# Two modulated transformer layers with mixed attention, feed-forward and key-selected experts

A Trainium2 kernel in raw Bass, and a series of changes to it. Each change is traced through the code, then its result is given.

The kernel runs three transformer layers over 256 token rows held in `X`, with one instruction stream each on the tensor, scalar, vector and sync engines. The sync engine streams weight chunks into a three-slot `ring`, and from the fourth on each load waits for the release of the chunk three places earlier. The tensor engine claims the eight PSUM banks in turn through `claim`, which waits on a `drained` semaphore, and signals finished tiles on a `filled` semaphore; the scalar and vector engines drain them. Each norm squares on the scalar engine in `root`, scales on the vector engine in `scale`, and, except for `end1` and `end2`, is transposed by the tensor engine for the next product. The modulation vectors are summed by `modulation_sum` into `acc_ada`, folded over partitions by `fold`, and stored in `MOD` by `modulation_put`, interleaved with the feed-forward loops.

## The inputs

The reference program's inputs, by name, type and shape:

~~~text
x: float32 [1, 256, 1024]
mem: float32 [1, 256, 1024]
norm_mix: float32 [1, 1024]
w_in: float32 [1, 1024, 1956]
q_norm: float32 [1, 256]
w_uq: float32 [1, 256, 384]
kv_norm: float32 [1, 128]
w_ukv: float32 [1, 128, 768]
f_bias: float32 [1, 4]
rel_bias: float32 [1, 4, 192]
out_norm: float32 [1, 1024]
w_o: float32 [1, 1024, 1024]
norm_cross: float32 [1, 1024]
norm_mem: float32 [1, 1024]
w_cq: float32 [1, 1024, 512]
w_ckv: float32 [1, 1024, 1024]
w_co: float32 [1, 512, 1024]
norm_ffn: float32 [1, 1024]
w_gu: float32 [1, 1024, 5632]
w_down: float32 [1, 2816, 1024]
final_norm: float32 [1024]
c_2: float32 [1, 1024]
positions_2: int32 [1, 256]
ada_w_2: float32 [2, 1024, 6144]
ada_b_2: float32 [2, 6144]
norm_mix_2: float32 [2, 1024]
norm_ffn_2: float32 [2, 1024]
ev_w_in_2: float32 [1, 1024, 1536]
ev_g_v_2: float32 [1, 512]
ev_w_s_2: float32 [1, 4, 128, 128]
ev_b_s_2: float32 [1, 4, 128]
ev_w_pool_2: float32 [1, 4, 128, 128]
ev_pool_scale_2: float32 [1, 512]
ev_w_out_2: float32 [1, 1024, 1024]
od_w_in_2: float32 [1, 1024, 3072]
od_lam_q1_2: float32 [1, 64]
od_lam_k1_2: float32 [1, 64]
od_lam_q2_2: float32 [1, 64]
od_lam_k2_2: float32 [1, 64]
od_g_sub_2: float32 [1, 128]
od_w_out_2: float32 [1, 1024, 1024]
peer_w_q_2: float32 [2, 1024, 8, 256]
peer_sub_keys_2: float32 [2, 8, 2, 128, 128]
peer_u_2: float32 [2, 16384, 1024]
peer_v_2: float32 [2, 16384, 1024]
final_norm_2: float32 [1024]
~~~

## The kernel

This version passes the check below. Parts that the changes do not touch are left out, as marked.

~~~python
from contextlib import ExitStack
import numpy as np
import concourse.bass as bass
from concourse import mybir
P = 128
D = 1024
KT = D // P
T = 256
NB = T // P
EPS = 1e-6
NEG = -1e30
MLA_H, NOPE, ROPE, MLA_V = 4, 64, 32, 128
QK = NOPE + ROPE
FFN = 2816
FT = FFN // P
HEADS8, TOPK, NKEYS = 8, 16, 128
SETS = 2 * HEADS8
TILES = NKEYS
SUB = 2.0 ** -40
SUB_MAX = 2.0 ** 26
SUM_MAX = 3.4028234663852886e38 * SUB * SUB
LAM_INIT = 0.8 - 0.6 * float(np.exp(-0.3))
WINDOWS = (2, 4, 8, 16)
F32 = mybir.dt.float32
I32 = mybir.dt.int32
U32 = mybir.dt.uint32
ALU = mybir.AluOpType
ACT = mybir.ActivationFunctionType
AX = mybir.AxisListType.X
SLOTS = 3
SLOT = 4096
UV_SLOTS = 4
UV = 2 * D
GROUP = 4
COLS = {}
# ... lines 36 to 42 left out
NCOLS = _at
# ... lines 44 to 53 left out
STREAM = _plan()
WIN = (0, 416, 928, 1188, 1700, 1956)
SIZE = {("mla",): 2 * 384 + 768, ("evs",): 1024, ("down", 5): 2048, ("keys", 0): 2048, ("keys", 1): 2048}
SIZE |= {("win", i): KT * (WIN[i + 1] - WIN[i]) for i in range(5)}
BEFORE_EXPERTS = {("keys", 0): 0, ("keys", 1): 1}
def program(nc, d, out, probes=None, upto=99):
    ctx = ExitStack()
    with ctx:
        def sb(name, n, dt=F32):
            return ctx.enter_context(nc.sbuf_tensor(name, [P, n], dt))
        sems = {}
        def sem(name):
            if name not in sems:
                sems[name] = ctx.enter_context(nc.semaphore(name))
            return sems[name]
        X = sb("X", NB * D)[:, :].rearrange("p (b n) -> p b n", b=NB)
        HN = sb("HN", NB * D)[:, :].rearrange("p (b n) -> p b n", b=NB)
        hn_flat = HN.rearrange("p b n -> p (b n)")
        HT = sb("HT", KT * T)[:, :].rearrange("p (k t) -> p k t", k=KT)
# ... lines 73 to 76 left out
        MOD = sb("MOD", 96)
# ... lines 78 to 83 left out
        ps = ctx.enter_context(nc.psum_tensor("ps", [P, 8, 512], F32))
        def col(name, i=0, n=None):
            a, w = COLS[name]
            return cols[:, a + i:a + i + (w if n is None else n)]
        class Region:
            def __init__(self, at=0):
                self.at = at
            def take(self, n, dt=None):
                a = arena[:, self.at:self.at + n]
                self.at += n
                assert self.at <= T * NKEYS, self.at
                return a if dt is None else a.bitcast(dt)
        def r3(a, n):
            return a.rearrange("p (a b) -> p a b", a=n)
# ... lines 98 to 116 left out
        rtmp = r3(one.take(4 * 64), 4)
        flb = one.take(2 * 4 * T).rearrange("p (b h k) -> p b h k", b=2, h=4)
        nfl = one.take(2 * 4 * P).rearrange("p (b h k) -> p b h k", b=2, h=4)
        ymix = r3(one.take(2 * D), NB)
        s_buf = one.take(2 * D).rearrange("p (u m k) -> p u m k", u=2, m=4)
        p_buf = one.take(2 * D).rearrange("p (u m k) -> p u m k", u=2, m=4)
        pt_buf = one.take(2 * D).rearrange("p (u m a q) -> p u m a q", u=2, m=4, a=2)
        mem_t = r3(one.take(KT * T), KT)
        mem = r3(one.take(2 * D), NB)
        acc_ada = r3(mem.rearrange("p b n -> p (b n)")[:, 0:1024], 2)
        cross_k = r3(one.take(4 * T), 4)
        cross_v = r3(one.take(2 * 512), NB)
        cross_q, cross_t = fqk, mq_t
        cross_o = r3(cqk.rearrange("p a b -> p (a b)"), NB)
        ffn = Region(start_reuse)
        act_t = r3(ffn.take(FT * T), FT)
        silu_g = r3(ffn.take(2 * 512), 2)
        diag_f = ffn.take(D)
        two = Region()
# ... lines 136 to 180 left out
        gates = arena[:, :].rearrange("p (t i) -> p t i", i=NKEYS)
        ones = sb("ones", P)[:, :]
        eps = small[:, 0:1]
        unit = small[:, 1:2]
        fz = r3(small[:, 2:34], 4).rearrange("p a (b h) -> p a b h", b=2)
        mx = r3(small[:, 34:42], 2)
        sums = r3(small[:, 42:50], 2)
        rinv = r3(small[:, 50:58], 2)
        coef = small[:, 58:62]
        lam2 = small[:, 62:64]
        wcoef = r3(stat[:, 228:236], 2)
        posf = stat[:, 236:238]
        cact = sb("cact", 8)
        def norm(src, dst, segs, junk=None):
            return dict(src=src, dst=dst, segs=segs, junk=junk or dst)
        whole = [(0, D)]
        NORMS = {
            "mix": norm(lambda b: X[:, b, :], lambda b: HN[:, b, :], whole),
            "mem": norm(lambda b: mem[:, b, :], lambda b: mem[:, b, :], whole,
                        lambda b: mem_t.rearrange("p k t -> p (k t)")[:, b * D:(b + 1) * D]),
            "lat": norm(lambda b: pa[:, b, 0:384], lambda b: lat_n[:, b, :], [(0, 256), (256, 384)]),
            "y": norm(lambda b: ymix[:, b, :], lambda b: HN[:, b, :], [(0, 512), (512, 768), (768, 1024)]),
            "cross": norm(lambda b: X[:, b, :], lambda b: HN[:, b, :], whole),
            "ffn": norm(lambda b: X[:, b, :], lambda b: HN[:, b, :], whole),
            "end1": norm(lambda b: X[:, b, :], lambda b: HN[:, b, :], whole),
            "mix_0": norm(lambda b: X[:, b, :], lambda b: HN[:, b, :], whole),
            "peer_0": norm(lambda b: X[:, b, :], lambda b: HN[:, b, :], whole),
            "mix_1": norm(lambda b: X[:, b, :], lambda b: HN[:, b, :], whole),
            "sub": norm(lambda b: do[:, b, :], lambda b: HN[:, b, :], [(128 * h, 128 * h + 128) for h in range(8)]),
            "peer_1": norm(lambda b: X[:, b, :], lambda b: HN[:, b, :], whole),
            "end2": norm(lambda b: X[:, b, :], lambda b: HN[:, b, :], whole),
        }
        at = 0
        for k, (name, n) in enumerate(NORMS.items()):
            n["no"], n["col"] = k, at
            at += 2 * len(n["segs"])
        assert at <= 76, at
        ss, rms, rstd = stat[:, 0:76], stat[:, 76:152], stat[:, 152:228]
        PAIRED = (0, 2, 1, 3)
        def unit_of(kind, b, g=0):
            u = dict(kind=kind, b=b)
            if kind == "mla":
                u["qk"] = [[(mq_t[0:QK, h, b * P:(b + 1) * P], mk_t[0:QK, h, :])] for h in range(4)]
                u["v"] = lambda kb, h: mkv[:, kb, h * 192 + 64:(h + 1) * 192]
                u["scale"], u["dv"], u["mask"] = float(QK) ** -0.5, 128, chunked
                u["out"] = ymix[:, b, 0:512]
            elif kind == "fox":
                u["qk"] = []
                for h in PAIRED:
                    q = slice(64 * (h % 2), 64 * (h % 2) + 64)
                    pairs = [(fqk[q, h // 2, b * P:(b + 1) * P], fqk[q, 2 + h // 2, :])]
                    for s in range(NB):
                        pairs.append((tri[:, s, b * P:(b + 1) * P], flb[:, s, h, :]))
                        pairs.append((nfl[:, s, h, :], tri[:, s, :]))
                    u["qk"].append(pairs)
                u["v"] = lambda kb, m: pc[:, kb, PAIRED[m] * 64:(PAIRED[m] + 1) * 64]
                u["scale"], u["dv"], u["mask"] = 0.125, 64, causal
                u["out"] = ymix[:, b, 512:768]
            elif kind == "chk":
                u["qk"] = []
                for h in PAIRED:
                    q = slice(64 * (h % 2), 64 * (h % 2) + 64)
                    u["qk"].append([(cqk[q, h // 2, b * P:(b + 1) * P], cqk[q, 2 + h // 2, :])])
                u["v"] = lambda kb, m: pe_[:, kb, PAIRED[m] * 64:(PAIRED[m] + 1) * 64]
                u["scale"], u["dv"], u["mask"] = 0.125, 64, "rel"
                u["out"] = ymix[:, b, 768:1024]
            elif kind == "cross":
                u["qk"] = [[(cross_q[:, h, b * P:(b + 1) * P], cross_k[:, h, :])] for h in range(4)]
                u["v"] = lambda kb, h: cross_v[:, kb, h * P:(h + 1) * P]
                u["scale"], u["dv"], u["mask"] = float(P) ** -0.5, 128, None
                u["out"] = cross_o[:, b, :]
            else:
                u["qk"] = []
                for i in range(4):
                    h, q = 2 * g + i % 2, slice(64 * (i // 2), 64 * (i // 2) + 64)
                    u["qk"].append([(dq_t[q, h, b * P:(b + 1) * P], dk_t[q, h, :])])
                u["v"] = lambda kb, i: proj[:, kb, 2048 + (2 * g + i % 2) * P:2048 + (2 * g + i % 2 + 1) * P]
                u["scale"], u["dv"], u["mask"] = 0.125, 128, causal_3
                u["out"] = do[:, b, 2 * g * P:(2 * g + 2) * P]
            return u
        ATT = {"self": [unit_of(k, b) for k in ("mla", "fox", "chk") for b in range(NB)],
# ... lines 262 to 273 left out
        def weights(name):
            s = chunk_no[name] % SLOTS
            return ring[:, s * SLOT:s * SLOT + SIZE.get(name, SLOT)]
        def wait_weights(eng, name):
            i = chunk_no[name]
            eng.wait_ge(sem(f"arrived{i % SLOTS}"), 16 * (i // SLOTS + 1))
        def tile(name):
            return ps[:, tile_no[name] % 8, :]
        def wait_tile(eng, name):
            i = tile_no[name]
            eng.wait_ge(sem(f"filled{i % 8}"), i // 8 + 1)
            return tile(name)
        def drained(ins, name):
            ins.then_inc(sem(f"drained{tile_no[name] % 8}"), 1)
# ... lines 288 to 292 left out
        NG = T // GROUP
        block = ctx.enter_context(nc.Block())
        @block.tensor
        def _(pe):
            def claim(name):
                i = len(tile_no)
                tile_no[name] = i
                if i >= 8:
                    pe.wait_ge(sem(f"drained{i % 8}"), i // 8)
                return ps[:, i % 8, :]
            def publish(ins, name):
                ins.then_inc(sem(f"filled{tile_no[name] % 8}"), 1)
                return sem(f"filled{tile_no[name] % 8}"), tile_no[name] // 8 + 1
            def rows(chunk, name, src, w, n, nk=KT):
                for b in range(NB):
                    t = claim((name, b))
                    for k in range(nk):
                        mm = pe.matmul(t[:, 0:n], src[:, k, b * P:(b + 1) * P], w[:, k, :],
                                       start=(k == 0), stop=(k == nk - 1))
                    released[chunk] = publish(mm, (name, b))
            def turned(chunk, name, src, w, n):
                for i in range(n // 256):
# ... lines 315 to 319 left out
                    released[chunk] = publish(mm, (name, i))
            def turn(norm, nk=KT, src=None, waits=True):
                n = NORMS[norm]
                pe.wait_ge(sem("normed"), n["no"] + 1)
                for b in range(NB):
                    for i in range(0, nk, 4):
# ... lines 326 to 328 left out
                        publish(mm, (norm, b, i))
            def turn_heads(name, src, width, heads):
                for b in range(NB):
                    for i in range(0, heads, 4):
# ... lines 333 to 362 left out
            def attention(units):
                scores(units[0])
                for i, u in enumerate(units):
                    if i + 1 < len(units):
                        scores(units[i + 1])
                    turn_probs(u)
                    values(u)
            def fold(l, j):
                i = 12 * l + j
                pe.wait_ge(sem("ada_summed"), i + 1)
                t = claim(("ada", l, j))
                for c in range(4):
                    mm = pe.matmul(t[:, c:c + 1], acc_ada[:, i % 2, c * P:(c + 1) * P], ones[:, 0:1], start=True, stop=True)
                publish(mm, ("ada", l, j))
            ada_left = [(l, j) for l in range(2) for j in range(12)]
            def next_fold():
                fold(*ada_left.pop(0))
            def spread(name, diag, n=8):
                pe.wait_ge(sem("diag"), SPREADS[name] + 1)
                for i in range(0, n, 4):
                    t = claim(("spread", name, i))
                    for k in range(i, i + 4):
                        mm = pe.matmul(t[:, (k - i) * P:(k - i + 1) * P], ones, diag[:, k * P:(k + 1) * P], start=True, stop=True)
                    publish(mm, ("spread", name, i))
            pe.wait_ge(sem("consts"), 48)
# ... lines 388 to 404 left out
            for half in range(2):
                for b in range(NB):
# ... lines 407 to 409 left out
                    released[("mla",)] = publish(mm, ("mkv", half, b))
            pe.wait_ge(sem("h_ready"), H_READY["mem"])
            wait_weights(pe, ("ck",))
            turned(("ck",), "ck", mem_t, r3(weights(("ck",)), KT), 512)
# ... lines 414 to 459 left out
            for c in range(6):
                name = ("down", c)
                wait_weights(pe, name)
                nk = 4 if c < 5 else 2
                w = r3(weights(name), nk)
                for k in range(nk):
                    kt = 4 * c + k
                    for b in range(NB):
                        for half in range(2):
                            mm = pe.matmul(down[2 * b + half], act_t[:, kt, b * P:(b + 1) * P], w[:, k, half * 512:(half + 1) * 512],
                                           start=(kt == 0), stop=(kt == FT - 1))
                            if kt == FT - 1:
                                released[name] = publish(mm, ("down", b, half))
                if c < 5:
                    mm.then_inc(sem("down_read"), 1)
                    released[name] = (sem("down_read"), c + 1)
                if c < 4:
                    next_fold()
            for _ in range(2):
                next_fold()
            spread("end1", diag_f)
            def experts(l):
                turn(f"peer_{l}")
                pe.wait_ge(sem("h_ready"), H_READY[f"peer_{l}"])
                for i in range(4):
                    name = ("pq", l, i)
                    wait_weights(pe, name)
                    turned(name, name, HT, r3(weights(name), KT), 512)
# ... lines 488 to 504 left out
                for bank in range(8):
                    pe.wait_ge(sem(f"drained{bank}"), (len(tile_no) - 1 - bank) // 8 + 1)
                def gate_products(u, ready, stored):
                    pe.wait_ge(sem("hot"), ready)
# ... lines 509 to 521 left out
                for bank in range(8):
                    pe.wait_ge(sem(f"drained{bank}"), (len(tile_no) - 1 - bank) // 8 + 1)
                def expert_scores(s, a, arrived):
                    pe.wait_ge(sem(f"expert_arrived{s}"), arrived)
                    for k in range(KT):
                        mm = pe.matmul(ps[:, 4 + a, 0:T], uv[:, s, k * P:(k + 1) * P], HT[:, k, :],
                                       start=(k == 0), stop=(k == KT - 1))
                    mm.then_inc(sem("expert_scored"), 1)
# ... lines 530 to 537 left out
                R = TILES // UV_SLOTS
# ... lines 539 to 560 left out
            pe.wait_ge(sem("stored"), STORED["ev"])
            wait_weights(pe, ("evs",))
            w = weights(("evs",))
            pe.wait_ge(sem("pool_mat"), 32)
# ... lines 565 to 592 left out
            for i in range(6):
                wait_weights(pe, ("od", i))
                rows(("od", i), ("od", i), HT, r3(weights(("od", i)), KT), 512)
            for a in range(2):
                pe.wait_ge(sem("roped"), 2 + a)
                turn_heads(("dq_t", "dk_t")[a], dqk[:, a], P, 8)
            pe.wait_ge(sem("heads_turned"), 14)
            pe.wait_ge(sem("stored"), STORED["od"])
            attention(ATT["diff"])
            turn("sub")
            pe.wait_ge(sem("h_ready"), H_READY["sub"])
            spread("g1_1", diag_3)
            for i in range(2):
                wait_weights(pe, ("odo", i))
                rows(("odo", i), ("odo", i), HT, r3(weights(("odo", i)), KT), 512)
            experts(1)
            spread("end2", diag_3)
        @block.scalar
        def _(act):
            own = [0]
            def step(ins):
                own[0] += 1
                ins.then_inc(sem("act_steps"), 1)
            def settle():
                act.wait_ge(sem("act_steps"), own[0])
            def root(name):
                n = NORMS[name]
                for b in range(NB):
                    for i, (lo, hi) in enumerate(n["segs"]):
                        c = n["col"] + b * len(n["segs"]) + i
                        step(act.activation(n["junk"](b)[:, lo:hi], n["src"](b)[:, lo:hi], ACT.Square, accum_out=ss[:, c:c + 1]))
                settle()
                ns = len(n["segs"])
                groups = []
                for i, (lo, hi) in enumerate(n["segs"]):
                    if groups and groups[-1][2] == hi - lo:
                        groups[-1][1] += 1
                    else:
                        groups.append([i, i + 1, hi - lo])
                for b in range(NB):
                    for g, (i, j, width) in enumerate(groups):
                        c = n["col"] + b * ns
                        ins = act.activation(rms[:, c + i:c + j], ss[:, c + i:c + j], ACT.Sqrt, bias=vec[:, 58:59] if name == "sub" else eps,
                                             scale=1.0 / width)
                        if b == NB - 1 and g == len(groups) - 1:
                            ins.then_inc(sem("rooted"), 1)
            def store(dst, name, func=ACT.Copy, src=None):
                t = wait_tile(act, name)
                ins = act.activation(dst, t if src is None else src(t), func)
                drained(ins, name)
            def stored(name):
                last = name_of_last[0]
                i = tile_no[last]
                act.wait_ge(sem(f"drained{i % 8}"), i // 8 + 1)
                act.sem_inc(sem("stored"), 1)
            name_of_last = [None]
            def put(dst, name, func=ACT.Copy, src=None):
                store(dst, name, func, src)
                name_of_last[0] = name
            def soft(u):
                k = u["no"] % 2
                act.wait_ge(sem("maxima"), u["no"] + 1)
                for m in range(4):
                    ins = act.activation(u["p"][:, m, :], u["s"][:, m, :], ACT.Exp, bias=mx[:, k, m:m + 1], accum_out=sums[:, k, m:m + 1])
                ins.then_inc(sem("probs"), 1)
            def put_probs(u):
                for half in range(2):
                    put(u["pt"][:, 2 * half:2 * half + 2].rearrange("p m a q -> p (m a q)"), ("pt", u["no"], half))
                i = tile_no[("pt", u["no"], 1)]
                act.wait_ge(sem(f"drained{i % 8}"), i // 8 + 1)
                act.sem_inc(sem("probs_turned"), 1)
            def attention(units):
                for u in units:
                    soft(u)
                    put_probs(u)
# ... lines 668 to 699 left out
            settle()
            act.activation(fz[:, 3], fz[:, 2], ACT.Ln, bias=unit).then_inc(sem("forget_ln"), 1)
            for name, dst in (("mq_t", mq_t), ("mk_t", mk_t)):
                for b in range(NB):
# ... lines 704 to 710 left out
            attention(ATT["self"])
            act.wait_ge(sem("y_ready"), 1)
            root("y")
            act.wait_ge(sem("x_ready"), X_READY["wo"])
            root("cross")
            for i in range(2):
# ... lines 717 to 719 left out
            for b in range(NB):
# ... lines 721 to 723 left out
                act.sem_inc(sem("heads_turned"), 1)
            act.wait_ge(sem("x_ready"), X_READY["wco"])
            root("ffn")
            for i in range(FT // 2):
# ... lines 728 to 732 left out
                act.sem_inc(sem("silu"), 1)
            act.wait_ge(sem("x_ready"), X_READY["down"])
            root("end1")
            def experts(l):
                act.wait_ge(sem("x_ready"), X_READY[f"mix_{l}"])
                root(f"peer_{l}")
                for i in range(4):
                    for j in range(2):
                        s = 4 * i + 2 * j
                        put(pq_t[:, s:s + 2].rearrange("p a t -> p (a t)"), (("pq", l, i), j))
                stored(f"pq_{l}")
                for b in range(NB):
                    for i in range(0, SETS, 4):
                        put(sc[:, b, i:i + 4].rearrange("p s n -> p (s n)"), (f"sc_{l}", b, i))
                    stored(f"sc_{l}_{b}")
                for b in range(NB):
                    act.wait_ge(sem("gate_in"), 2 * l + b + 1)
                    act.activation(chosen[:, b, 2], fin_v[:, b], ACT.Exp).then_inc(sem("gate_exp"), 1)
                act.wait_ge(sem("slots"), 2 * l + 2)
                def keep_gates(u, made, at_):
                    act.wait_ge(sem("gates_made"), made)
                    act.activation(arena[:, bass.ds(at_, GROUP * P)], ps[:, 6 + u, :], ACT.Copy).then_inc(sem("gates_stored"), 1)
                with act.Fori(0, NG // 2) as i:
                    for u in range(2):
                        keep_gates(u, i * 2 + (l * NG + u + 1), i * (2 * GROUP * P) + u * GROUP * P)
                for i in range(0, 8, 4):
                    put(g2_row[:, i * P:(i + 4) * P], ("spread", f"g2_{l}", i))
                i = tile_no[("spread", f"g2_{l}", 4)]
                act.wait_ge(sem(f"drained{i % 8}"), i // 8 + 1)
                act.sem_inc(sem("g2_row"), 1)
                with act.Fori(0, TILES // 2) as i:
                    for a in range(2):
                        act.wait_ge(sem("expert_scored"), i * 2 + (l * TILES + a + 1))
                        act.activation(act_e[:, a, :], ps[:, 4 + a, 0:T], ACT.Gelu).then_inc(sem("expert_act"), 1)
            act.wait_ge(sem("x_ready"), X_READY["end1"])
            root("mix_0")
            for i in range(2):
# ... lines 770 to 783 left out
            act.activation(bn.rearrange("p (b n) -> p b n", b=2)[:, :, 2:3], bn.rearrange("p (b n) -> p b n", b=2)[:, :, 1:2],
                           ACT.Sqrt, bias=eps).then_inc(sem("v_root"), 1)
            for i in range(0, 8, 4):
                put(diag_2[:, i * P:(i + 4) * P], ("spread", "g1_0", i))
            stored("g1_0")
            experts(0)
            act.wait_ge(sem("x_ready"), X_READY["peer_0"])
            root("mix_1")
            for i in range(6):
# ... lines 793 to 809 left out
            attention(ATT["diff"])
            act.wait_ge(sem("y_ready"), 2)
            root("sub")
            for i in range(0, 8, 4):
                put(rt3.rearrange("p a n -> p (a n)")[:, i * P:(i + 4) * P], ("spread", "g1_1", i))
            stored("g1_1")
            experts(1)
            act.wait_ge(sem("x_ready"), X_READY["peer_1"])
            root("end2")
        @block.vector
        def _(dve):
            own = [0]
            def step(ins):
                own[0] += 1
                ins.then_inc(sem("dve_steps"), 1)
            def settle(but=0):
                if own[0] > but:
                    dve.wait_ge(sem("dve_steps"), own[0] - but)
            def bc(a, n):
                return a.unsqueeze(2).to_broadcast([a.shape[0], a.shape[1], n])
            def scale(name):
                n = NORMS[name]
                dve.wait_ge(sem("rooted"), n["no"] + 1)
                a, b_ = n["col"], n["col"] + 2 * len(n["segs"])
                step(dve.reciprocal(rstd[:, a:b_], rms[:, a:b_]))
                settle()
                if name == "sub":
                    step(dve.scalar_tensor_tensor(out=rstd[:, a:b_], in0=ss[:, a:b_], scalar=SUM_MAX, in1=rstd[:, a:b_], op0=ALU.is_le, op1=ALU.mult))
                    settle()
                for b in range(NB):
                    for i, (lo, hi) in enumerate(n["segs"]):
                        c = n["col"] + b * len(n["segs"]) + i
                        ins = dve.tensor_scalar(n["dst"](b)[:, lo:hi], n["src"](b)[:, lo:hi], rstd[:, c:c + 1], None, ALU.mult)
                        if b == NB - 1 and i == len(n["segs"]) - 1:
                            ins.then_inc(sem("normed"), 1)
                        else:
                            step(ins)
            def gain(name, dst, g, shift=None, nk=KT):
                ins = None
                for b in range(NB):
                    for i in range(0, nk, 4):
                        j = min(i + 4, nk)
                        t = wait_tile(dve, (name, b, i))
                        part = dst[:, i:j, b * P:(b + 1) * P]
                        ins = dve.tensor_tensor(part, r3(t[:, 0:(j - i) * P], j - i), bc(g[:, i:j], P), ALU.mult)
                        drained(ins, (name, b, i))
                wait_own_tile((name, b, i))
                if shift is not None:
                    for b in range(NB):
                        part = dst[:, :, b * P:(b + 1) * P]
                        step(dve.tensor_tensor(part, part, bc(shift, P), ALU.add))
                    settle()
                dve.sem_inc(sem("h_ready"), 1)
            def wait_own_tile(name):
                i = tile_no[name]
                dve.wait_ge(sem(f"drained{i % 8}"), i // 8 + 1)
            def add_to_x(tiles, row=None):
                for (b, half), name in tiles:
                    t = wait_tile(dve, name)
                    part = X[:, b, half * 512:(half + 1) * 512]
                    if row is None:
                        drained(dve.tensor_tensor(part, part, t, ALU.add), name)
                    else:
                        tmp = hn_flat[:, (2 * b + half) * 512:(2 * b + half + 1) * 512]
                        drained(dve.tensor_tensor(tmp, t, row[:, half * 512:(half + 1) * 512], ALU.mult), name)
                        wait_own_tile(name)
                        step(dve.tensor_tensor(part, part, tmp, ALU.add))
                wait_own_tile(name)
                settle()
                dve.sem_inc(sem("x_ready"), 1)
            def soft(u):
# ... lines 881 to 893 left out
                wait_own_tile(("s", u["no"], 1))
                dve.tensor_reduce(mx[:, k, :], u["s"], AX, ALU.max, negate=True).then_inc(sem("maxima"), 1)
            def weigh(u):
                k = u["no"] % 2
# ... lines 898 to 919 left out
            def attention(units):
                soft(units[0])
                for i, u in enumerate(units):
                    if i + 1 < len(units):
                        soft(units[i + 1])
                    weigh(u)
                wait_own_tile(("o", units[-1]["no"]))
                settle()
            ada_sum = [(l, j) for l in range(2) for j in range(12)]
            ada_put = list(ada_sum)
            def modulation_sum():
                l, j = ada_sum.pop(0)
                i = 12 * l + j
                name = ("ada", l, j)
                if i == 0:
                    dve.wait_ge(sem("cact"), 1)
                wait_weights(dve, name)
                w = r3(weights(name), KT)
                acc = acc_ada[:, i % 2]
                for k in range(KT):
                    for h in range(2):
                        part, wk = acc[:, h * 256:(h + 1) * 256], w[:, k, h * 256:(h + 1) * 256]
                        if k == 0:
                            ins = dve.tensor_scalar(part, wk, cact[:, 0:1], None, ALU.mult)
                        else:
                            settle(1)
                            ins = dve.scalar_tensor_tensor(out=part, in0=wk, scalar=cact[:, k:k + 1], in1=part, op0=ALU.mult, op1=ALU.add)
                        step(ins)
                settle()
                dve.sem_inc(sem("ada_summed"), 1)
                released[name] = (sem("ada_summed"), i + 1)
            def modulation_put():
                l, j = ada_put.pop(0)
                name = ("ada", l, j)
                t = wait_tile(dve, name)
                at_ = 48 * l + 4 * j
                drained(dve.tensor_tensor(MOD[:, at_:at_ + 4], t[:, 0:4], col("ada_b", at_, 4), ALU.add), name)
                return name
            def mod(l, i):
                return MOD[:, 48 * l + 8 * i:48 * l + 8 * i + 8]
            def mod_gain(g, l, i):
                step(dve.scalar_tensor_tensor(out=vec[:, 16 * l + 8 * (i > 1):16 * l + 8 * (i > 1) + 8], in0=mod(l, i), scalar=1.0,
                                              in1=g, op0=ALU.add, op1=ALU.mult))
                settle()
                return vec[:, 16 * l + 8 * (i > 1):16 * l + 8 * (i > 1) + 8]
            def diagonal(name, dst, v, n=8):
                settle()
                dve.tensor_tensor(r3(dst[:, 0:n * P], n), ident.unsqueeze(1).to_broadcast([P, n, P]), bc(v, P), ALU.mult)\
                   .then_inc(sem("diag"), 1)
            def rotate(dst1, dst2, x1, x2, c, s, tmp):
                settle()
                for i, (x, y) in enumerate(((x1, c), (x2, s), (x1, s), (x2, c))):
                    step(dve.tensor_tensor(tmp[i], x, y, ALU.mult))
                settle()
                step(dve.tensor_tensor(dst1, tmp[0], tmp[1], ALU.subtract))
                step(dve.tensor_tensor(dst2, tmp[2], tmp[3], ALU.add))
            dve.memset(ones, 1.0).then_inc(sem("made"), 1)
            dve.memset(eps, EPS).then_inc(sem("made"), 1)
            dve.memset(unit, 1.0).then_inc(sem("made"), 1)
            dve.wait_ge(sem("consts"), 48)
# ... lines 980 to 988 left out
            gain("mem", mem_t, col("norm_mem"))
            dve.wait_ge(sem("stored"), STORED["pc"])
            step(dve.tensor_tensor(fz[:, 0], pc[:, :, 256:260], col("f_bias").unsqueeze(1).to_broadcast([P, NB, 4]), ALU.add))
            settle()
# ... lines 993 to 1041 left out
            for i in range(FT // 2):
                dve.wait_ge(sem("silu"), i + 1)
                t = wait_tile(dve, (("gu", i), 1))
                ins = dve.tensor_tensor(act_t[:, 2 * i:2 * i + 2, :], r3(silu_g[:, i % 2], 2), r3(t, 2), ALU.mult)
                drained(ins, (("gu", i), 1))
                wait_own_tile((("gu", i), 1))
                dve.sem_inc(sem("act_ready"), 1)
                modulation_sum()
                modulation_put()
            for c in range(6):
                modulation_sum()
                if c < 4:
                    modulation_put()
            add_to_x([((b, half), ("down", b, half)) for b in range(NB) for half in range(2)])
            for _ in range(2):
                modulation_put()
            diagonal("end1", diag_f, col("final_norm"))
            scale("end1")
            def end_rows(name, dst):
                dve.wait_ge(sem("normed"), NORMS[name]["no"] + 1)
                for half in range(2):
                    t = wait_tile(dve, ("spread", name, 4 * half))
                    for b in range(NB):
                        ins = dve.tensor_tensor(dst[:, b, half * 512:(half + 1) * 512], HN[:, b, half * 512:(half + 1) * 512], t, ALU.mult)
                        if b == NB - 1:
                            drained(ins, ("spread", name, 4 * half))
                        else:
                            step(ins)
                settle()
                wait_own_tile(("spread", name, 4))
                dve.sem_inc(sem("x_ready"), 1)
# ... lines 1073 to 1159 left out
                def one_hots(u, at_):
                    for t in range(GROUP):
                        dve.tensor_scalar(hot[:, u, 0, t, :], iota, slots_t[:, 0, bass.ds(at_ + t, 1)], None, ALU.is_equal)
                        ins = dve.tensor_scalar(hot[:, u, 1, t, :], iota, slots_t[:, 1, bass.ds(at_ + t, 1)],
                                                slots_t[:, 2, bass.ds(at_ + t, 1)], ALU.is_equal, ALU.mult)
                    ins.then_inc(sem("hot"), 1)
# ... lines 1166 to 1197 left out
            dve.wait_ge(sem("pool_mat"), 32)
            wait_weights(dve, ("evs",))
            w = weights(("evs",))
            step(dve.tensor_tensor(ws_m, r3(w[:, 0:512], 4), tri_2.unsqueeze(1).to_broadcast([P, 4, P]), ALU.mult))
# ... lines 1202 to 1257 left out
            settle()
            step(dve.tensor_tensor(ang[:, 3], ang[:, 3], ang[:, 1], ALU.add))
            settle()
            step(dve.tensor_scalar(ang[:, 3], ang[:, 3], lim, -lim, ALU.min, ALU.max))
            settle()
            dve.sem_inc(sem("angles"), 1)
            for i in range(2):
                step(dve.tensor_tensor(lam_p[:, i, :], lam_in[:, 2 * i, :], lam_in[:, 2 * i + 1, :], ALU.mult))
            settle()
            step(dve.tensor_reduce(lam2, lam_p, AX, ALU.add))
            settle()
            dve.sem_inc(sem("lam_in"), 1)
            step(dve.memset(coef, 1.0))
            step(dve.memset(vec[:, 58:59], EPS * SUB * SUB))
            step(dve.tensor_scalar(vec[:, 56:57], col("g_sub"), 1.0 - LAM_INIT, None, ALU.mult))
            scale("mix_1")
            g = mod_gain(col("norm_mix_2", 8, 8), 1, 1)
            gain("mix_1", HT, g, mod(1, 0))
            dve.wait_ge(sem("lam_exp"), 1)
            step(dve.tensor_tensor(vec[:, 57:58], lam2[:, 1:2], lam2[:, 0:1], ALU.subtract))
            settle()
            for i in (2, 3):
                step(dve.tensor_scalar(coef[:, i:i + 1], vec[:, 57:58], LAM_INIT, None, ALU.subtract))
            dve.wait_ge(sem("rotation"), 2)
            for a in range(2):
                dve.wait_ge(sem("stored"), STORED[f"od{2 * a + 1}"])
                for b in range(NB):
                    x = proj[:, b, a * D:(a + 1) * D].rearrange("p (m n) -> p m n", m=16)
                    y = dqk[:, a, b, :].rearrange("p (m n) -> p m n", m=16)
                    c = ang[:, 5, b, :].unsqueeze(1).to_broadcast([P, 16, 32])
                    s = ang[:, 4, b, :].unsqueeze(1).to_broadcast([P, 16, 32])
                    rotate(y[:, :, 0:32], y[:, :, 32:64], x[:, :, 0:32], x[:, :, 32:64], c, s, [r3(rt3[:, i, :], 16) for i in range(4)])
                settle()
                dve.sem_inc(sem("roped"), 1)
            attention(ATT["diff"])
            step(dve.tensor_scalar(do, do, SUB, SUB_MAX, ALU.mult, ALU.min))
            settle()
            step(dve.tensor_scalar(do, do, -SUB_MAX, None, ALU.max))
            settle()
            dve.sem_inc(sem("y_ready"), 1)
            scale("sub")
            gain("sub", HT, vec[:, 56:57].to_broadcast([P, 8]))
            diagonal("g1_1", diag_3, mod(1, 2))
            dve.wait_ge(sem("stored"), STORED["g1_1"])
            add_to_x([((b, i), (("odo", i), b)) for i in range(2) for b in range(NB)], rt3.rearrange("p a n -> p (a n)"))
            experts(1)
            diagonal("end2", diag_3, col("final_norm_2"))
            scale("end2")
            end_rows("end2", HN)
        @block.sync
        def _(sp):
            sp.dma_start(X.rearrange("p b n -> p (b n)"), d["x"]).then_inc(sem("x_loaded"), 16)
            sp.dma_start(cols[:, :], d["cols"]).then_inc(sem("consts"), 16)
            sp.dma_start(ident, d["perm"][:, 0:P]).then_inc(sem("consts"), 16)
            sp.dma_start(iota, d["perm"][:, P:2 * P]).then_inc(sem("consts"), 16)
            def load(i):
                name = STREAM[i]
                if i >= SLOTS:
                    s, v = released[STREAM[i - SLOTS]]
                    sp.wait_ge(s, v)
                sp.dma_start(weights(name), d["stream"][i, :, 0:SIZE.get(name, SLOT)]).then_inc(sem(f"arrived{i % SLOTS}"), 16)
            def load_experts(l):
                for j in range(SLOTS):
                    i = chunk_no[("keys", l)] - j
                    s, v = released[STREAM[i]]
                    sp.wait_ge(s, v)
                for s in range(UV_SLOTS):
                    sp.dma_start(uv[:, s, :], d["experts"][l, s]).then_inc(sem(f"expert_arrived{s}"), 16)
                table = d["experts"][l]
                with sp.Fori(1, TILES // UV_SLOTS) as i:
                    for s in range(UV_SLOTS):
                        sp.wait_ge(sem("expert_used"), i * UV_SLOTS + (l * TILES + s + 1 - UV_SLOTS))
                        sp.dma_start(uv[:, s, :], table[bass.ds(i * UV_SLOTS + s, 1)].rearrange("o p n -> (o p) n"))\
                          .then_inc(sem(f"expert_arrived{s}"), 16)
                sp.wait_ge(sem("expert_used"), (l + 1) * TILES)
            load(0)
            sp.dma_start(mem.rearrange("p b n -> p (b n)"), d["mem"]).then_inc(sem("mem_loaded"), 16)
            load(1)
            sp.dma_start(arena[:, 0:3 * 2 * T], d["masks"]).then_inc(sem("masks"), 16)
            sp.dma_start(rot.rearrange("p b n -> p (b n)"), d["rot"]).then_inc(sem("masks"), 16)
            sp.dma_start(relb.rearrange("p b h k -> p (b h k)"), d["rel"]).then_inc(sem("masks"), 16)
            sp.dma_start(pos_i[:, :], d["pos"]).then_inc(sem("masks"), 16)
            for i in range(2, len(STREAM)):
                name = STREAM[i]
                if name == ("evs",):
                    sp.wait_ge(sem("x_ready"), X_READY["end1"])
                    sp.dma_start(pool_mat.rearrange("p s g t -> p (s g t)"), d["pool"]).then_inc(sem("pool_mat"), 16)
                    sp.dma_start(tri_2, d["masks"][:, 4 * T:4 * T + P]).then_inc(sem("pool_mat"), 16)
                load(i)
                if name[0] == "keys":
                    load_experts(name[1])
                if name == ("keys", 0):
                    sp.dma_start(causal_3.rearrange("p b k -> p (b k)"), d["masks"][:, 0:2 * T]).then_inc(sem("consts3"), 16)
                    sp.dma_start(inv_f, d["inv_f"]).then_inc(sem("consts3"), 16)
                    sp.dma_start(lam_in.rearrange("p a n -> p (a n)"), d["lam"]).then_inc(sem("consts3"), 16)
            sp.wait_ge(sem("x_ready"), X_READY["end2"])
            for b in range(NB):
                sp.dma_start(out[0, b * P:(b + 1) * P, :], HN[:, b, :]).then_inc(sem("written"), 16)
            sp.wait_ge(sem("written"), 16 * NB)
H_READY = {n: i + 1 for i, n in enumerate(("mix", "lat", "mem", "y", "cross", "ffn", "mix_0", "even_y", "peer_0", "mix_1", "sub", "peer_1"))}
X_READY = {n: i + 1 for i, n in enumerate(("wo", "wco", "down", "end1", "mix_0", "peer_0", "mix_1", "peer_1", "end2"))}
STORED = {n: i + 1 for i, n in enumerate(("pc", "win", "mla", "cv", "wcq", "vg", "ev", "g1_0", "pq_0", "sc_0_0", "sc_0_1",
                                          "od1", "od3", "od", "g1_1", "pq_1", "sc_1_0", "sc_1_1"))}
SPREADS = {n: i for i, n in enumerate(("end1", "b_s", "g1_0", "g2_0", "g1_1", "g2_1", "end2"))}
def _tiles(w):
    k, n = w.shape
    return w.reshape(k // P, P, n).transpose(1, 0, 2).reshape(P, -1)
# ... lines 1365 to 1409 left out
    def cv(x):
        return np.asarray(x).reshape(-1, P).T
# ... lines 1412 to 1452 left out
def kernel(**inputs):
# ... lines 1454 to 1457 left out
    d = {k: nc.dram_tensor(f"in_{k}", v.shape, mybir.dt.from_np(v.dtype), kind="ExternalInput").ap() for k, v in arrays.items()}
    out = nc.dram_tensor("out_0", (1, T, D), F32, kind="ExternalOutput").ap()
# ... lines 1460 to 1463 left out
~~~

## The check

Each version is built for the chip and then run in the instruction-level simulator with its race detector on. The run must end, and the outputs must be finite and agree with the reference within bounds. A version can fail by a data race (a PSUM bank conflict among them), a semaphore race, a deadlock, NaN or inf, wrong values, a read of memory that it has not written, or a refusal by the build. The simulator fills memory that was never written with NaN and refuses most reads of bytes that still belong to an earlier tile.

## Change 1, to the kernel above

This one passes the check and is taken as given; a later change starts from it.

~~~diff
--- before.py
+++ after.py
@@ -1339,6 +1339,14 @@
             sp.dma_start(pos_i[:, :], d["pos"]).then_inc(sem("masks"), 16)
             for i in range(2, len(STREAM)):
                 name = STREAM[i]
+                if probes and name in (("evs",), ("pq", 0, 0), ("od", 0), ("odo", 0), ("pq", 1, 0)):
+                    k_ = {("evs",): 0, ("pq", 0, 0): 1, ("od", 0): 2, ("pq", 1, 0): 3, ("odo", 0): 4}[name]
+                    sp.wait_ge(sem("x_ready"), [4, 5, 6, 7, 6][k_])
+                    if k_ == 4:
+                        sp.wait_ge(sem("y_ready"), 2)
+                    src_ = do if k_ == 4 else X
+                    sp.dma_start(probes[k_], src_.rearrange("p b n -> p (b n)")).then_inc(sem("dbg"), 16)
+                    sp.wait_ge(sem("dbg"), 16 * [1, 2, 3, 5, 4][k_])
                 if name == ("evs",):
                     sp.wait_ge(sem("x_ready"), X_READY["end1"])
                     sp.dma_start(pool_mat.rearrange("p s g t -> p (s g t)"), d["pool"]).then_inc(sem("pool_mat"), 16)
~~~

## Change 2, on top of change 1

~~~diff
--- before.py
+++ after.py
@@ -123,7 +123,7 @@
         pt_buf = one.take(2 * D).rearrange("p (u m a q) -> p u m a q", u=2, m=4, a=2)
         mem_t = r3(one.take(KT * T), KT)
         mem = r3(one.take(2 * D), NB)
-        acc_ada = r3(mem.rearrange("p b n -> p (b n)")[:, 0:1024], 2)
+        acc_ada = r3(mem.rearrange("p b n -> p (b n)"), 4)
         cross_k = r3(one.take(4 * T), 4)
         cross_v = r3(one.take(2 * 512), NB)
         cross_q, cross_t = fqk, mq_t
@@ -191,6 +191,7 @@
         wcoef = r3(stat[:, 228:236], 2)
         posf = stat[:, 236:238]
         cact = sb("cact", 8)
+        newton = sb("newton", 32)
         def norm(src, dst, segs, junk=None):
             return dict(src=src, dst=dst, segs=segs, junk=junk or dst)
         whole = [(0, D)]
@@ -216,6 +217,14 @@
             at += 2 * len(n["segs"])
         assert at <= 76, at
         ss, rms, rstd = stat[:, 0:76], stat[:, 76:152], stat[:, 152:228]
+        def widths(segs):
+            groups = []
+            for i, (lo, hi) in enumerate(segs):
+                if groups and groups[-1][2] == hi - lo:
+                    groups[-1][1] += 1
+                else:
+                    groups.append([i, i + 1, hi - lo])
+            return groups
         PAIRED = (0, 2, 1, 3)
         def unit_of(kind, b, g=0):
             u = dict(kind=kind, b=b)
@@ -372,7 +381,7 @@
                 pe.wait_ge(sem("ada_summed"), i + 1)
                 t = claim(("ada", l, j))
                 for c in range(4):
-                    mm = pe.matmul(t[:, c:c + 1], acc_ada[:, i % 2, c * P:(c + 1) * P], ones[:, 0:1], start=True, stop=True)
+                    mm = pe.matmul(t[:, c:c + 1], acc_ada[:, i % 4, c * P:(c + 1) * P], ones[:, 0:1], start=True, stop=True)
                 publish(mm, ("ada", l, j))
             ada_left = [(l, j) for l in range(2) for j in range(12)]
             def next_fold():
@@ -623,12 +632,7 @@
                         step(act.activation(n["junk"](b)[:, lo:hi], n["src"](b)[:, lo:hi], ACT.Square, accum_out=ss[:, c:c + 1]))
                 settle()
                 ns = len(n["segs"])
-                groups = []
-                for i, (lo, hi) in enumerate(n["segs"]):
-                    if groups and groups[-1][2] == hi - lo:
-                        groups[-1][1] += 1
-                    else:
-                        groups.append([i, i + 1, hi - lo])
+                groups = widths(n["segs"])
                 for b in range(NB):
                     for g, (i, j, width) in enumerate(groups):
                         c = n["col"] + b * ns
@@ -935,7 +939,7 @@
                     dve.wait_ge(sem("cact"), 1)
                 wait_weights(dve, name)
                 w = r3(weights(name), KT)
-                acc = acc_ada[:, i % 2]
+                acc = acc_ada[:, i % 4]
                 for k in range(KT):
                     for h in range(2):
                         part, wk = acc[:, h * 256:(h + 1) * 256], w[:, k, h * 256:(h + 1) * 256]
~~~

The change gives `acc_ada` four slots over all of `mem` instead of two over its first half, allocates `newton`, and moves the grouping of segments into `widths`. Two things are to be checked: whether the second half of `mem` holds nothing still needed when `modulation_sum` writes there, and whether each `acc_ada` slot is rewritten only after `fold` has read it.

`mem` has 2 x 1,024 columns, so four slots have 512 each, and slots 2 and 3 are `mem[:, 1, :]`. The tensor engine transposes the memory rows into the tiles `("mem", b, i)`. `gain("mem", mem_t, col("norm_mem"))` waits for all four of them, two for each `b`, and leaves the values in `mem_t`, from which the `("ck",)` product reads. The printed `modulation_sum` loops follow that `gain` on the vector queue, so both halves of `mem` are spent by then. `cross_k` is taken behind all 2,048 columns.

Sum and `fold` both index by `i % 4`. `modulation_put` waits for the tile that `fold` publishes on its last matmul; the Trainium skill's page "TensorE: Matmul & The Clock Gate" says matmuls complete in program order, so all reads of the slot are over. Each feed-forward pass does a sum, then the put of the step before. In the `down` loop passes 4 and 5 have sums only, but they rewrite the slots of passes 0 and 1, whose puts have returned. Every rewrite in the printed loops is covered.

Verdict: it passes the check.

Result: the version passed the check.

## Change 3, on top of change 2

~~~diff
--- before.py
+++ after.py
@@ -123,7 +123,7 @@
         pt_buf = one.take(2 * D).rearrange("p (u m a q) -> p u m a q", u=2, m=4, a=2)
         mem_t = r3(one.take(KT * T), KT)
         mem = r3(one.take(2 * D), NB)
-        acc_ada = r3(mem.rearrange("p b n -> p (b n)"), 4)
+        acc_ada = r3(mem.rearrange("p b n -> p (b n)")[:, 0:1024], 2)
         cross_k = r3(one.take(4 * T), 4)
         cross_v = r3(one.take(2 * 512), NB)
         cross_q, cross_t = fqk, mq_t
@@ -191,7 +191,6 @@
         wcoef = r3(stat[:, 228:236], 2)
         posf = stat[:, 236:238]
         cact = sb("cact", 8)
-        newton = sb("newton", 32)
         def norm(src, dst, segs, junk=None):
             return dict(src=src, dst=dst, segs=segs, junk=junk or dst)
         whole = [(0, D)]
@@ -381,7 +380,7 @@
                 pe.wait_ge(sem("ada_summed"), i + 1)
                 t = claim(("ada", l, j))
                 for c in range(4):
-                    mm = pe.matmul(t[:, c:c + 1], acc_ada[:, i % 4, c * P:(c + 1) * P], ones[:, 0:1], start=True, stop=True)
+                    mm = pe.matmul(t[:, c:c + 1], acc_ada[:, i % 2, c * P:(c + 1) * P], ones[:, 0:1], start=True, stop=True)
                 publish(mm, ("ada", l, j))
             ada_left = [(l, j) for l in range(2) for j in range(12)]
             def next_fold():
@@ -939,7 +938,7 @@
                     dve.wait_ge(sem("cact"), 1)
                 wait_weights(dve, name)
                 w = r3(weights(name), KT)
-                acc = acc_ada[:, i % 4]
+                acc = acc_ada[:, i % 2]
                 for k in range(KT):
                     for h in range(2):
                         part, wk = acc[:, h * 256:(h + 1) * 256], w[:, k, h * 256:(h + 1) * 256]
@@ -1343,14 +1342,6 @@
             sp.dma_start(pos_i[:, :], d["pos"]).then_inc(sem("masks"), 16)
             for i in range(2, len(STREAM)):
                 name = STREAM[i]
-                if probes and name in (("evs",), ("pq", 0, 0), ("od", 0), ("odo", 0), ("pq", 1, 0)):
-                    k_ = {("evs",): 0, ("pq", 0, 0): 1, ("od", 0): 2, ("pq", 1, 0): 3, ("odo", 0): 4}[name]
-                    sp.wait_ge(sem("x_ready"), [4, 5, 6, 7, 6][k_])
-                    if k_ == 4:
-                        sp.wait_ge(sem("y_ready"), 2)
-                    src_ = do if k_ == 4 else X
-                    sp.dma_start(probes[k_], src_.rearrange("p b n -> p (b n)")).then_inc(sem("dbg"), 16)
-                    sp.wait_ge(sem("dbg"), 16 * [1, 2, 3, 5, 4][k_])
                 if name == ("evs",):
                     sp.wait_ge(sem("x_ready"), X_READY["end1"])
                     sp.dma_start(pool_mat.rearrange("p s g t -> p (s g t)"), d["pool"]).then_inc(sem("pool_mat"), 16)
~~~

The change returns `acc_ada` to two slots in the first half of `mem`, and removes `newton` and the probe copies, while keeping `widths`. Two things are to be checked: whether `modulation_sum` rewrites an `acc_ada` slot only after the `fold` of two steps earlier has read it, and whether `widths` gives `root` the right segment groups for every norm.

`modulation_sum` writes `acc_ada[:, i % 2]` and `fold` reads the same index, in slots of 512 columns, so step `i` overwrites what step `i - 2` left. `modulation_put` waits for the tile that `fold` publishes on its last of four matmuls; the Trainium skill's page "TensorE: Matmul & The Clock Gate" says matmuls complete in program order, so the whole slot has been read. In the eleven feed-forward passes each sum is followed by the put of the step before. Passes 0 to 3 of the `down` loop also do a sum, then the put of the step before. Pass 4 rewrites the slot of pass 2, whose put has returned; pass 5 rewrites that of pass 3, whose put stands behind the loop. Up to pass 4 no slot is rewritten early.

`widths` extends a group while the width stays equal. A whole row gives `[0, 1, 1024]`; `lat` gives `[0, 1, 256]` and `[1, 2, 128]`; `y` gives `[0, 1, 512]` and `[1, 3, 256]`; `sub` gives `[0, 8, 128]`. `root` applies `scale=1.0 / width` to columns `c + i:c + j`, so each column gets its own width.

Verdict: it passes the check.

Result: the version passed the check.

## Change 4, to the kernel above

~~~diff
--- before.py
+++ after.py
@@ -16,9 +16,6 @@
 HEADS8, TOPK, NKEYS = 8, 16, 128
 SETS = 2 * HEADS8
 TILES = NKEYS
-SUB = 2.0 ** -40
-SUB_MAX = 2.0 ** 26
-SUM_MAX = 3.4028234663852886e38 * SUB * SUB
 LAM_INIT = 0.8 - 0.6 * float(np.exp(-0.3))
 WINDOWS = (2, 4, 8, 16)
 F32 = mybir.dt.float32
@@ -473,9 +470,6 @@
                 if c < 5:
                     mm.then_inc(sem("down_read"), 1)
                     released[name] = (sem("down_read"), c + 1)
-                if c < 4:
-                    next_fold()
-            for _ in range(2):
                 next_fold()
             spread("end1", diag_f)
             def experts(l):
@@ -632,8 +626,7 @@
                 for b in range(NB):
                     for g, (i, j, width) in enumerate(groups):
                         c = n["col"] + b * ns
-                        ins = act.activation(rms[:, c + i:c + j], ss[:, c + i:c + j], ACT.Sqrt, bias=vec[:, 58:59] if name == "sub" else eps,
-                                             scale=1.0 / width)
+                        ins = act.activation(rms[:, c + i:c + j], ss[:, c + i:c + j], ACT.Sqrt, bias=eps, scale=1.0 / width)
                         if b == NB - 1 and g == len(groups) - 1:
                             ins.then_inc(sem("rooted"), 1)
             def store(dst, name, func=ACT.Copy, src=None):
@@ -833,9 +826,6 @@
                 a, b_ = n["col"], n["col"] + 2 * len(n["segs"])
                 step(dve.reciprocal(rstd[:, a:b_], rms[:, a:b_]))
                 settle()
-                if name == "sub":
-                    step(dve.scalar_tensor_tensor(out=rstd[:, a:b_], in0=ss[:, a:b_], scalar=SUM_MAX, in1=rstd[:, a:b_], op0=ALU.is_le, op1=ALU.mult))
-                    settle()
                 for b in range(NB):
                     for i, (lo, hi) in enumerate(n["segs"]):
                         c = n["col"] + b * len(n["segs"]) + i
@@ -1050,11 +1040,8 @@
                 modulation_put()
             for c in range(6):
                 modulation_sum()
-                if c < 4:
-                    modulation_put()
+                modulation_put()
             add_to_x([((b, half), ("down", b, half)) for b in range(NB) for half in range(2)])
-            for _ in range(2):
-                modulation_put()
             diagonal("end1", diag_f, col("final_norm"))
             scale("end1")
             def end_rows(name, dst):
@@ -1268,7 +1255,6 @@
             settle()
             dve.sem_inc(sem("lam_in"), 1)
             step(dve.memset(coef, 1.0))
-            step(dve.memset(vec[:, 58:59], EPS * SUB * SUB))
             step(dve.tensor_scalar(vec[:, 56:57], col("g_sub"), 1.0 - LAM_INIT, None, ALU.mult))
             scale("mix_1")
             g = mod_gain(col("norm_mix_2", 8, 8), 1, 1)
@@ -1290,10 +1276,6 @@
                 settle()
                 dve.sem_inc(sem("roped"), 1)
             attention(ATT["diff"])
-            step(dve.tensor_scalar(do, do, SUB, SUB_MAX, ALU.mult, ALU.min))
-            settle()
-            step(dve.tensor_scalar(do, do, -SUB_MAX, None, ALU.max))
-            settle()
             dve.sem_inc(sem("y_ready"), 1)
             scale("sub")
             gain("sub", HT, vec[:, 56:57].to_broadcast([P, 8]))
~~~

The change runs `next_fold` and `modulation_put` in every pass of the `down` loops, and removes the `SUB` scaling, clamping, mask and bias of the `sub` norm. Two things are to be checked: whether the `sub` norm stays finite and agrees with the reference without them, and whether each `claim` in `next_fold` can be granted while the `down` tiles are still accumulating.

`root("sub")` squares `do` into `ss`. The deleted lines scaled `do` by 2^-40 and clamped it at 2^26, which kept a sum over 128 columns at or below 2^59. Without them an element above 2^64 squares past the float32 range. Whether or not such values occur, `attention(ATT["diff"])` and `scale("sub")` stand far behind the `down` loop on the vector queue, so the claims decide first.

The four `down` tiles are written from pass 0 and published only at `kt == FT - 1`, in pass 5, so they hold four of eight banks throughout. `next_fold` now claims one tile in every pass. Passes 0 to 3 use the four free banks; the claim of pass 4 falls on a `down` bank and waits for its drain. The drain is in `add_to_x`, which waits for tiles that pass 5 publishes, and pass 5 stands behind the claim on the tensor queue. The vector engine, too, waits in the `modulation_put` of pass 4 for that same fold. Nothing can move: the kernel deadlocks.

Verdict: it deadlocks.

Result: the version deadlocked.

~~~text
DeadlockException: Deadlock detected!
simulate(): machine quiescent with 64 timeline(s) still parked — deadlock:
  core 0 I-1327: parked on DeviceAcquire { device: Engine { engine: PE, component: WAIT_STAGE }, role: OTHER, parts: DeviceParts { mask: 65535, mode: 0 } }
  core 0 I-1327: parked on SemWait { wait: SyncWait { sync_type: semaphore, id: 121, ant_name: Some("drained6"), wait_mode: sem_ge_imm, wait_value: Some(17), wait_reg: None }, receive_overhead_ns: 29 }
  core 0 I-1328: parked on DeviceAcquire { device: Engine { engine: PE, component: WAIT_STAGE }, role: OTHER, parts: DeviceParts { mask: 65535, mode: 0 } }
  core 0 I-1329: parked on DeviceAcquire { device: Engine { engine: PE, component: WAIT_STAGE }, role: OTHER, parts: DeviceParts { mask: 65535, mode: 0 } }
[cut]
~~~

## Change 5, on top of change 2

~~~diff
--- before.py
+++ after.py
@@ -835,7 +835,22 @@
                 n = NORMS[name]
                 dve.wait_ge(sem("rooted"), n["no"] + 1)
                 a, b_ = n["col"], n["col"] + 2 * len(n["segs"])
-                step(dve.reciprocal(rstd[:, a:b_], rms[:, a:b_]))
+                r = rstd[:, a:b_]
+                step(dve.reciprocal(r, rms[:, a:b_]))
+                mean, sq = newton[:, 0:b_ - a], newton[:, 16:16 + b_ - a]
+                e = EPS * SUB * SUB if name == "sub" else EPS
+                ns = len(n["segs"])
+                for b in range(NB):
+                    for i, j, width in widths(n["segs"]):
+                        step(dve.tensor_scalar(mean[:, b * ns + i:b * ns + j], ss[:, a + b * ns + i:a + b * ns + j], 1.0 / width, e, ALU.mult, ALU.add))
+                settle()
+                step(dve.tensor_tensor(sq, r, r, ALU.mult))
+                settle()
+                step(dve.tensor_tensor(sq, sq, mean, ALU.mult))
+                settle()
+                step(dve.tensor_scalar(sq, sq, -0.5, 1.5, ALU.mult, ALU.add))
+                settle()
+                step(dve.tensor_tensor(r, r, sq, ALU.mult))
                 settle()
                 if name == "sub":
                     step(dve.scalar_tensor_tensor(out=rstd[:, a:b_], in0=ss[:, a:b_], scalar=SUM_MAX, in1=rstd[:, a:b_], op0=ALU.is_le, op1=ALU.mult))
@@ -1343,14 +1358,6 @@
             sp.dma_start(pos_i[:, :], d["pos"]).then_inc(sem("masks"), 16)
             for i in range(2, len(STREAM)):
                 name = STREAM[i]
-                if probes and name in (("evs",), ("pq", 0, 0), ("od", 0), ("odo", 0), ("pq", 1, 0)):
-                    k_ = {("evs",): 0, ("pq", 0, 0): 1, ("od", 0): 2, ("pq", 1, 0): 3, ("odo", 0): 4}[name]
-                    sp.wait_ge(sem("x_ready"), [4, 5, 6, 7, 6][k_])
-                    if k_ == 4:
-                        sp.wait_ge(sem("y_ready"), 2)
-                    src_ = do if k_ == 4 else X
-                    sp.dma_start(probes[k_], src_.rearrange("p b n -> p (b n)")).then_inc(sem("dbg"), 16)
-                    sp.wait_ge(sem("dbg"), 16 * [1, 2, 3, 5, 4][k_])
                 if name == ("evs",):
                     sp.wait_ge(sem("x_ready"), X_READY["end1"])
                     sp.dma_start(pool_mat.rearrange("p s g t -> p (s g t)"), d["pool"]).then_inc(sem("pool_mat"), 16)
~~~

The change refines `rstd` in `scale` with one Newton step computed in `newton`, and removes the probe copies. Two things are to be checked: whether `r * r * mean` stays finite and accurate for every norm, extreme sums in `ss` included, and whether `settle()` separates each write of `mean`, `sq` and `r` from its next reader within the 32 columns of `newton`.

`r` starts as the reciprocal of `rms`, and `mean` is rebuilt as `ss / width + e` with the bias `root` used. So `r * r * mean` is 1 up to twice the relative error of `r`, and `1.5 - 0.5 * sq` reduces an error d to about 1.5 d squared. For `sub` the clamp at 2^26 keeps `ss` at or below 2^59; at the other end `e` is about 8.3e-31, so `r * r` stays below 1.3e30. The other norms have widths of at least 128, so a finite `ss` gives a `mean` below 2^121 and an `r * r` that does not underflow; with `EPS` it stays near 1e6 or less. The `SUM_MAX` mask still follows.

`b_ - a` is at most 2 * 8 = 16, for `sub`, so `mean` ends at column 15 and `sq` at column 31. `settle()` waits for `dve_steps` to reach `own[0]`, and one stands after the `mean` writes, after each of the three writes of `sq`, and after the product into `r`. Each reader finds its operand complete.

Verdict: it passes the check.

Result: the version passed the check.

## Change 6, on top of change 2

~~~diff
--- before.py
+++ after.py
@@ -835,7 +835,22 @@
                 n = NORMS[name]
                 dve.wait_ge(sem("rooted"), n["no"] + 1)
                 a, b_ = n["col"], n["col"] + 2 * len(n["segs"])
-                step(dve.reciprocal(rstd[:, a:b_], rms[:, a:b_]))
+                r = rstd[:, a:b_]
+                step(dve.reciprocal(r, rms[:, a:b_]))
+                mean, sq = newton[:, 0:b_ - a], newton[:, 16:16 + b_ - a]
+                e = EPS * SUB * SUB if name == "sub" else EPS
+                ns = len(n["segs"])
+                for b in range(NB):
+                    for i, j, width in widths(n["segs"]):
+                        step(dve.tensor_scalar(mean[:, b * ns + i:b * ns + j], ss[:, a + b * ns + i:a + b * ns + j], 1.0 / width, e, ALU.mult, ALU.add))
+                settle()
+                step(dve.tensor_tensor(sq, r, r, ALU.mult))
+                settle()
+                step(dve.tensor_tensor(sq, sq, mean, ALU.mult))
+                settle()
+                step(dve.tensor_scalar(sq, sq, -0.5, 1.5, ALU.mult, ALU.add))
+                settle()
+                step(dve.tensor_tensor(r, r, sq, ALU.mult))
                 settle()
                 if name == "sub":
                     step(dve.scalar_tensor_tensor(out=rstd[:, a:b_], in0=ss[:, a:b_], scalar=SUM_MAX, in1=rstd[:, a:b_], op0=ALU.is_le, op1=ALU.mult))
@@ -939,7 +954,7 @@
                     dve.wait_ge(sem("cact"), 1)
                 wait_weights(dve, name)
                 w = r3(weights(name), KT)
-                acc = acc_ada[:, i % 4]
+                acc = acc_ada[:, i % 2]
                 for k in range(KT):
                     for h in range(2):
                         part, wk = acc[:, h * 256:(h + 1) * 256], w[:, k, h * 256:(h + 1) * 256]
~~~

The change refines `rstd` in `scale` with one Newton step computed in `newton`, and makes `modulation_sum` index `acc_ada` by `i % 2`. Two things are to be checked: whether the Newton step keeps `rstd` finite and accurate for every norm, and whether `fold` reads, for each `i`, the `acc_ada` slot that `modulation_sum` wrote for that `i`.

The widest norm, `sub`, has 2 * 8 = 16 columns, so `mean` and `sq` fill `newton[:, 0:16]` and `newton[:, 16:32]`, with a `settle()` between each write and its reader. `r` starts at the reciprocal of `rms` and `e` matches the bias of `root`, so `sq` is near 1 before the factor `1.5 - 0.5 * sq`, and `r` stays finite with its error reduced. That place holds.

The version it starts from splits all 2,048 columns of `mem` into four slots, and `fold` reads `acc_ada[:, i % 4, c * P:(c + 1) * P]`. The sum now goes to `acc_ada[:, i % 2]`. For i = 2 it lands in slot 0 while `fold` reads slot 2, which is `mem[:, 1, 0:512]`, half a block of the `mem` norm; for i = 3 it is slot 1 against slot 3. Twelve of the 24 steps thus fold the wrong columns. As `12 * l` is a multiple of 4, j = 2 and 3 fill `mod(l, 1)`, which `mod_gain(col("norm_mix_2", 8, 8), 1, 1)` uses. The output is wrong.

Verdict: it gives wrong values.

Result: the version gave wrong values.

~~~text
output 0 (1, 256, 1024): relative error 1.299e+00 (under 2e-2 is asked for); farthest at (0, 186, 457): 211.955078125 for -56.47251510620117
~~~

## Change 7, to the kernel above

~~~diff
--- before.py
+++ after.py
@@ -226,22 +226,22 @@
                 u["out"] = ymix[:, b, 0:512]
             elif kind == "fox":
                 u["qk"] = []
-                for h in PAIRED:
+                for h in range(4):
                     q = slice(64 * (h % 2), 64 * (h % 2) + 64)
                     pairs = [(fqk[q, h // 2, b * P:(b + 1) * P], fqk[q, 2 + h // 2, :])]
                     for s in range(NB):
                         pairs.append((tri[:, s, b * P:(b + 1) * P], flb[:, s, h, :]))
                         pairs.append((nfl[:, s, h, :], tri[:, s, :]))
                     u["qk"].append(pairs)
-                u["v"] = lambda kb, m: pc[:, kb, PAIRED[m] * 64:(PAIRED[m] + 1) * 64]
+                u["v"] = lambda kb, h: pc[:, kb, h * 64:(h + 1) * 64]
                 u["scale"], u["dv"], u["mask"] = 0.125, 64, causal
                 u["out"] = ymix[:, b, 512:768]
             elif kind == "chk":
                 u["qk"] = []
-                for h in PAIRED:
+                for h in range(4):
                     q = slice(64 * (h % 2), 64 * (h % 2) + 64)
                     u["qk"].append([(cqk[q, h // 2, b * P:(b + 1) * P], cqk[q, 2 + h // 2, :])])
-                u["v"] = lambda kb, m: pe_[:, kb, PAIRED[m] * 64:(PAIRED[m] + 1) * 64]
+                u["v"] = lambda kb, h: pe_[:, kb, h * 64:(h + 1) * 64]
                 u["scale"], u["dv"], u["mask"] = 0.125, 64, "rel"
                 u["out"] = ymix[:, b, 768:1024]
             elif kind == "cross":
~~~

The change makes the `fox` and `chk` attention units take their heads in the order 0 to 3 instead of the order of `PAIRED`. Two things are to be checked: whether score matmuls that start at partitions 0 and 64 never write one PSUM bank at the same time, and whether `soft` and `weigh` treat masks and outputs in the order that `u["qk"]` and `u["v"]` use.

By `q = slice(64 * (h % 2), 64 * (h % 2) + 64)` heads 0 and 2 lie on partitions 0 to 63 and heads 1 and 3 on 64 to 127. A score block has 256 key columns, so four heads fill two tiles of 512, the second being `("s", u["no"], 1)`. With `range(4)` the first tile takes heads 0 and 1: matmuls from partition 0 and from partition 64 write the two halves of one bank. The Trainium skill's page "PSUM — Partial Sum Buffer" says different row tiles cannot write one bank at the same time and that software must order them. `claim` waits once per tile, not between its heads, and sharing the tensor queue is no such order. `ATT["self"]` lists `fox` before `chk`, so the conflict is met there, across four full-height `tri` products; in `chk` the two matmuls are neighbours, and a chip would collide.

`u["qk"]` and `u["v"]` change alike, index m now naming head m in both. The bank conflict comes before any result that `soft` or `weigh` makes from them.

Verdict: it fails with a data race.

Result: the version failed with a data race.

~~~text
PsumBankConflict: PSUM bank conflict (core 0): PE WRITE(ps) and the earlier PE WRITE(ps) both use PSUM bank 1, partitions 0-31, and nothing orders them: the earlier instruction is PE instruction #247 and engine PE is only synchronized with PE instructions through #238. PSUM collision: two Tensor Engine matmuls from different row tiles (stationary operands at SBUF partitions 0 and 64, tiling mode 64x128) write the same PSUM bank quadrant (partitions 0-127 and 0-127) without ordering. The PE array runs different row tiles of one tiling mode concurrently; on trn2 this is NRT error 1004 (PSUM_COLLISION) at 4 or more fp32 columns per matmul and silently wrong sums at 1-2 columns. Order the two with a semaphore wait, or put them on different banks. (neuron-cc's scheduler fences such pairs, in a pass concourse does not run; Tile serializes the accesses to each PSUM bank.)
[cut]
~~~
